# A change to a kernel

A Trainium2 kernel in raw Bass. Each change is traced through the code before it is run; then its result is given, and at the end why.

## The inputs

From the reference program:

~~~python
D_MODEL = 1024
BATCH = 1
SEQ = 1024
DEPTH = 2
DEC_BATCH = 1
DEC_SEQ = 64
PAST_LEN = 256
CHUNK = 64
Q_BLOCK = 128
N_EVEN = (DEPTH + 1) // 2
N_ODD = DEPTH // 2
HEAD_DIM = 64
H_A = 4
DK_A = HEAD_DIM
DV_A = 2 * HEAD_DIM
H_B = 8
DK_B = HEAD_DIM
H_C = D_MODEL // HEAD_DIM
C_PAST_CHUNKS = 8
C_BAND_PAST = C_PAST_CHUNKS * CHUNK
REL_CLIP = 256
D_FF = 4 * D_MODEL
NORM_EPS = 1e-6
A_QK = H_A * 2 * DK_A
A_V = H_A * DV_A
B_QK = H_B * DK_B
D_IN_EVEN = 2 * A_QK + A_V + 3 * B_QK + H_B
D_MIX = A_V + B_QK
NEG_INF = -1e30
kernel_name = 'hybrid_streaming_encoder_step'
_drawn_inputs = setup_inputs
def setup_inputs(seed: int = 0) -> dict:
    key = jax.random.key(seed)
    ks = jax.random.split(key, 32)
    def nrm(k, shape, scale=1.0):
        return scale * jax.random.normal(k, shape, jnp.float32)
    w_c = min(C_BAND_PAST, PAST_LEN)
    return {
        'x_prompt': nrm(ks[0], (BATCH, SEQ, D_MODEL)),
        'x_sample': nrm(ks[1], (DEC_BATCH, DEC_SEQ, D_MODEL)),
        'cache_a_k': nrm(ks[2], (N_EVEN, DEC_BATCH, PAST_LEN, H_A, 2 * DK_A)),
        'cache_a_v': nrm(ks[3], (N_EVEN, DEC_BATCH, PAST_LEN, H_A, DV_A)),
        'cache_b_k': nrm(ks[4], (N_EVEN, DEC_BATCH, PAST_LEN, H_B, DK_B)),
        'cache_b_v': nrm(ks[5], (N_EVEN, DEC_BATCH, PAST_LEN, H_B, DK_B)),
        'cache_b_logf': jax.nn.log_sigmoid(2.0 + nrm(ks[6], (N_EVEN, DEC_BATCH, PAST_LEN, H_B), 0.5)),
        'cache_c_k': nrm(ks[7], (N_ODD, DEC_BATCH, w_c, H_C, HEAD_DIM)),
        'cache_c_v': nrm(ks[8], (N_ODD, DEC_BATCH, w_c, H_C, HEAD_DIM)),
        'w_in_even': nrm(ks[9], (N_EVEN, D_MODEL, D_IN_EVEN), D_MODEL ** -0.5),
        'b_forget': 2.0 + nrm(ks[10], (N_EVEN, H_B), 0.1),
        'lam_q1': nrm(ks[11], (N_EVEN, DK_A), 0.1),
        'lam_k1': nrm(ks[12], (N_EVEN, DK_A), 0.1),
        'lam_q2': nrm(ks[13], (N_EVEN, DK_A), 0.1),
        'lam_k2': nrm(ks[14], (N_EVEN, DK_A), 0.1),
        'subln_g': 1.0 + nrm(ks[15], (N_EVEN, DV_A), 0.05),
        'w_out_even': nrm(ks[16], (N_EVEN, D_MIX, D_MODEL), D_MIX ** -0.5),
        'w_in_odd': nrm(ks[17], (N_ODD, D_MODEL, 3 * D_MODEL), D_MODEL ** -0.5),
        'rel_bias': nrm(ks[18], (N_ODD, H_C, 2 * REL_CLIP + 1), 0.5),
        'w_out_odd': nrm(ks[19], (N_ODD, D_MODEL, D_MODEL), D_MODEL ** -0.5),
        'g_pre_mix': 1.0 + nrm(ks[20], (DEPTH, D_MODEL), 0.05),
        'g_post_mix': 1.0 + nrm(ks[21], (DEPTH, D_MODEL), 0.05),
        'g_pre_ffn': 1.0 + nrm(ks[22], (DEPTH, D_MODEL), 0.05),
        'g_post_ffn': 1.0 + nrm(ks[23], (DEPTH, D_MODEL), 0.05),
        'w_ffn_up': nrm(ks[24], (DEPTH, D_MODEL, D_FF), D_MODEL ** -0.5),
        'w_ffn_down': nrm(ks[25], (DEPTH, D_FF, D_MODEL), D_FF ** -0.5),
    }
def setup_inputs(seed=0):
    import zlib
    import numpy as np
    out = dict(_drawn_inputs(seed))
    spreads = {}
    factors = {}
    for name, (base, spread) in spreads.items():
        noise = np.random.default_rng([zlib.crc32(name.encode()), seed]).standard_normal(out[name].shape)
        drawn = base * np.exp(spread * noise) if base else spread * noise
        out[name] = __import__('jax').numpy.asarray(drawn.astype(out[name].dtype))
    for name, factor in factors.items():
        out[name] = (out[name] * factor).astype(out[name].dtype)
    return out
~~~

## The kernel

This version passes the check below. Parts that the changes do not touch are left out, as marked.

~~~python
import concourse.bass as bass
from concourse import mybir
from contextlib import ExitStack, contextmanager
P = 128
D_MODEL, D_FF = 1024, 4096
KT_D = D_MODEL // P
N_PROMPT, N_SAMPLE, N_CACHE = 1024, 64, 256
TOK = N_PROMPT + N_SAMPLE
CHUNKS = [(0, 384), (384, 384), (768, 320)]
GROUPS = 8
FF_GROUPS = 8
KCOLS = N_PROMPT + N_CACHE + N_SAMPLE
# ... lines 13 to 36 left out
NEG = -1e30
# ... lines 38 to 54 left out
    def __init__(self, kind, layer, reps, per, units=0, att="", g0=0, proj=False, f=0, last=False, nxt=0):
        self.kind, self.layer, self.reps, self.per = kind, layer, reps, per
        self.units = units
        self.att, self.g0, self.proj = att, g0, proj
        self.f, self.last, self.nxt = f, last, nxt
        self.base, self.unit, self.loaded = {}, 0, 0
# ... lines 61 to 63 left out
        return sum(len(slot) for slot in self.slots[:max(s, 0)])
# ... lines 65 to 71 left out
        return max(k1 for k1 in self.blocks(self.spot(k)[0]) if k1 == k or self.tile(k1) // 4 == self.tile(k) // 4)
# ... lines 73 to 93 left out
FROM_ONE = ("S", "ttr", "T", "tA", "tD", "pv", "oe", "oa", "ot", "ost")
def make_sections():
# ... lines 96 to 112 left out
    for layer in (0, 1):
# ... lines 114 to 125 left out
        for f, reps in ((0, 1), (1, FF_GROUPS - 2), (FF_GROUPS - 1, 1)):
            last = f == FF_GROUPS - 1
            nxt = 4 if not last else 3 if layer == 0 else 0
            per = add(dict(D=36, evD=36, uhi=12, um=12, uu=12, whi=4 + nxt, wlo=4 + nxt), quad, stage_loads(range(nxt)))
            out.append(Section("FF", layer, reps, per, units=8, f=f, last=last, nxt=nxt))
    base, unit, loaded = add(dict(whi=4, wlo=4), quad, {name: 1 for name in FROM_ONE}), 0, 4
    for s in out:
        s.base, s.unit, s.loaded = dict(base), unit, loaded
# ... lines 134 to 139 left out
def section(kind, layer, last=False):
    return next(s for s in SECTIONS if s.kind == kind and s.layer == layer and (not last or s.last))
NORMS = {0: dict(pre=("pre_mix", 0)), 1: dict(post=("post_mix", 0), pre=("pre_ffn", 0)),
         2: dict(post=("post_ffn", 0), pre=("pre_mix", 1)), 3: dict(post=("post_mix", 1), pre=("pre_ffn", 1)),
         4: dict(post=("post_ffn", 1))}
JOBS = [(n, c, part) for n in range(5)
        for c, part in (((0, "post"), (0, "pre"), (1, "post"), (2, "post"), (1, "pre"), (2, "pre")) if n % 2 else
                        ((0, "post"), (1, "post"), (0, "pre"), (2, "post"), (1, "pre"), (2, "pre"))) if part in NORMS[n]]
GAINS = [(which, layer) for which in ("pre_mix", "post_mix", "pre_ffn", "post_ffn") for layer in (0, 1)]
def nth_of(n, c, part):
    return [j for j in JOBS if j[2] == part].index((n, c, part))
AFTER_OUT = {
    "act": dict(post_rq=(-7.3, 1.3, 5.5), pre_hi0=(-5.75, 2.75, 7.4), pre_sq0=(-5.25, 3.25, 7.9), pre_hi1=(-4.8, 3.7, 8.4),
# ... lines 153 to 159 stand in the diff
    "act": dict(post_rq=(1.05, 6.05, 11), pre_hi0=(2.5, 7.1, 12.5), pre_sq0=(2.9, 7.2, 12.9), pre_hi1=(3.5, 7.9, 13.5),
# ... lines 161 to 173 stand in the diff
def norm_pieces(engine, n, start, end):
    plan = AT_END if n == 4 else AFTER_OUT if n % 2 else AFTER_FF
    at = [(t, c, what) for what, ticks in plan[engine].items() for c, t in enumerate(ticks)]
    return [(c, what) for t, c, what in sorted(at) if start <= t < end]
SQUARES = {1: 2 * KT_D, 2: 3 * KT_D, 3: 2 * KT_D, 4: 3 * KT_D}
def squares_at(n, t=0):
    return sum(SQUARES[k] for k in range(1, n)) + t
# ... lines 181 to 187 left out
def build_program(nc, x_in, w_in, gains_in, subg_in, bf_in, lam_in, kcache, vcache, logf_cache, alibi, rel_bias,
# ... lines 189 to 192 left out
    with ctx:
# ... lines 194 to 202 left out
        XH, XL = own("XH", [P, 8 * TOK], f32r), own("XL", [P, 8 * TOK], f32r)
# ... lines 204 to 206 left out
        ident, mean = own("ident", [P, P]), own("mean", [P, P])
# ... lines 208 to 215 left out
        stats = own("stats", [P, 14])
# ... lines 217 to 220 left out
        XRES, _ = place("XRES", r, [P, 8 * TOK])
        U, _ = place("U", r, [P, 8 * TOK], f32r)
        ACC, z = place("ACC", r + xb, [P, 8 * TOK])
# ... lines 224 to 227 left out
        TS, _ = place("TS", z2, [P, 2, 384])
# ... lines 229 to 245 left out
        ZF, _ = place("ZF", f0, [8, KCOLS])
        FA, _ = place("FA", f0 + KCOLS * 4, [8, KCOLS])
        LF, f1 = place("LF", f0 + 4 * N_PROMPT * 4, [8, KCOLS])
# ... lines 249 to 253 left out
        NC, _ = place("NC", f0 - KCOLS * 4, [8, KCOLS])
# ... lines 255 to 261 left out
        ps = ctx.enter_context(nc.psum_tensor("ps", [P, 8, 512], f32))
        def semaphore(name):
            return ctx.enter_context(nc.semaphore("s_" + name))
        names = ("D evA evD "
# ... lines 266 to 269 left out
                 "ms rs on2 ot oa "
                 "ost os0 os1 os2 os3 ohi olo o7h o7l "
                 "uhi um uu").split()
# ... lines 273 to 279 stand in the diff
            if not isinstance(value, int) or value > 0:
                eng.wait_ge(sem[name], value)
        @contextmanager
# ... lines 283 to 288 left out
        def ct(buf, c, k, n=1):
            o, w = CHUNKS[c]
            return buf[:, 8 * o + k * w:8 * o + (k + n) * w]
        def gain(which, k):
            j = KT_D * GAINS.index(which) + k
            return G[:, j:j + 1]
# ... lines 295 to 298 left out
            eng.wait_ge(sem["rf"], JOBS.index((n, 2, "pre")) + 1)
# ... lines 300 to 327 left out
            sp.dma_start(G[:, :], gains_in).then_inc(sem["gain"], 16)
# ... lines 329 to 332 left out
            sp.dma_start(ct(XRES, 0, 4, 4), x_in[:, h:2 * h]).then_inc(sem["xi0"], 16)
# ... lines 334 to 351 left out
                        sp.wait_ge(sem["ps"], 3)
# ... lines 353 to 430 left out
                sp.wait_ge(sem["ya"], k // 2 + 1)
                sp.dma_start(y_out[:, 8 * o + k * w:8 * o + (k + 2) * w], ct(ACC, 2, k, 2)).then_inc(sem["yst"], 16)
            sp.wait_ge(sem["yst"], 64)
# ... lines 434 to 447 left out
            def norm(n, c, what):
                o, w = CHUNKS[c]
                cols = slice(8 * o, 8 * (o + w))
                if what == "post_load" and n in (2, 4):
                    pool.wait_ge(sem["D"], section("FF", n // 2 - 1, True).at(None, "D", 12 + (8 * (c + 1) if n == 2 else 0)))
                    pool.wait_ge(sem[f"xst{c}"], 16 * (n - 1))
                    dst = ct(XRES, c, 0, 8) if n == 2 else ct(XH, c, 0, 8).bitcast(f32)
                    pool.dma_start(dst, x_scr[n - 2][:, cols]).then_inc(sem[f"xl{c}"], 16)
                elif what == "post_a1":
                    pool.wait_ge(sem["xs"], 2 * nth_of(n, c, "post") + 2)
                    pool.wait_ge(sem[f"xl{c}"], 16 * n)
                    pool.tensor_tensor(ct(ACC, c, 4, 4), ct(XH, c, 4, 4).bitcast(f32), ct(ACC, c, 4, 4), ALU.subtract).then_inc(sem["xu"], 1)
                elif what == "post_store":
                    pool.wait_ge(sem["xu"], 2 * nth_of(n, c, "post") + 2)
                    if n == 4:
                        pool.dma_start(y_out[:, cols], ct(ACC, c, 0, 8)).then_inc(sem[f"xst{c}"], 16)
                    else:
                        pool.dma_start(x_scr[n - 1][:, cols], ct(XRES, c, 0, 8)).then_inc(sem[f"xst{c}"], 16)
# ... lines 466 to 471 left out
                pool.wait_ge(sem["sqo"], squares_at(n, t + 1))
                if first:
                    pool.tensor_copy(PSO[:, o:o + w], SQ[:, t % 2, 0:w]).then_inc(sem["sum"], 1)
                else:
                    pool.wait_ge(sem["sum"], squares_at(n, t))
                    pool.tensor_tensor(PSO[:, o:o + w], PSO[:, o:o + w], SQ[:, t % 2, 0:w], ALU.add).then_inc(sem["sum"], 1)
# ... lines 478 to 481 left out
            pool.wait_ge(sem["ps"], 3)
# ... lines 483 to 493 left out
                            pool.wait_ge(sem["flogf"], 2)
# ... lines 495 to 531 left out
                            pool.wait_ge(sem["S"], sec.at(None, "S"))
# ... lines 533 to 562 left out
        def _(act):
# ... lines 564 to 568 left out
            def norm(n, c, what):
                w = CHUNKS[c][1]
                h = int(what[-1]) if what[-1].isdigit() else 0
                if what.endswith("rq"):
                    j, cols = JOBS.index((n, c, what[:-3])), slice(CHUNKS[c][0], CHUNKS[c][0] + w)
                    act.wait_ge(sem["sta"], j + 1)
                    act.activation(RB[:, cols], ps[:, 6 + j % 2, 0:w], ACT.Abs_reciprocal_sqrt, bias=eps[:, 0:1], scale=2.0).then_inc(sem["zr"], 1)
                    act.wait_ge(sem["zr"], j + 1)
                    wait(act, "rf", j - 1)
                    act.activation(ZZH[:, j % 2, 0:w], RB[:, cols], ACT.Square).then_inc(sem["zs"], 1)
                    return
                if n == 0:
                    act.wait_ge(sem["gain"], 16)
                    act.wait_ge(sem["x0h" if (c, h) == (0, 0) else f"xi{c}"], 16)
                else:
                    act.wait_ge(sem["xu"], 2 * nth_of(n, c, "post") + h + 1)
                if what[:-1] == "pre_sq":
                    act.activation(ct(ACC, c, 4 * h, 4), ct(XRES, c, 4 * h, 4), ACT.Square).then_inc(sem["sqx"], 1)
                else:
                    for k in range(4 * h, 4 * h + 4):
                        ins = act.activation(ct(XH, c, k), ct(XRES, c, k), ACT.Copy, scale=gain(NORMS[n]["pre"], k))
                    ins.then_inc(sem["hh"], 1)
# ... lines 591 to 593 left out
            def square(n, t, src):
                wait(act, "sum", squares_at(n, t - 1))
# ... lines 596 to 600 left out
            act.activation(stats[:, 13:14], mean[:, 0:1], ACT.Copy)
            act.wait_ge(sem["gain"], 16)
            act.wait_ge(sem["x0q"], 16)
            for k in range(2):
                ins = act.activation(ct(XH, 0, k), ct(XRES, 0, k), ACT.Copy, scale=gain(("pre_mix", 0), k))
            ins.then_inc(sem["hq"], 1)
            act.wait_ge(sem["ld0"], 16)
            act.copy(WH[0][:, 0:4 * P], WS[0][:, 0:4 * P]).then_inc(sem["wha"], 1)
            act.wait_ge(sem["x0h"], 16)
            for k in range(2, 4):
# ... lines 611 to 617 stand in the diff
            norm(0, 0, "pre_sq1")
            hi_unit(first, None, 3, 3, 2, 0)
            norm(0, 1, "pre_hi0")
            norm(0, 1, "pre_hi1")
            norm(0, 1, "pre_sq0")
            norm(0, 1, "pre_sq1")
            norm(0, 0, "pre_rq")
            norm(0, 2, "pre_hi0")
            norm(0, 2, "pre_hi1")
            norm(0, 2, "pre_sq0")
            norm(0, 2, "pre_sq1")
            norm(0, 1, "pre_rq")
            act.wait_ge(sem["rbias"], 16)
            act.activation(RB1[:, 383:767], RB0[:, 129:513][:, ::-1], ACT.Copy, scale=-1.0).then_inc(sem["rel"], 1)
            act.activation(RB1[:, 767:768], RB0[:, 128:129], ACT.Copy, scale=-1.0).then_inc(sem["rel"], 1)
            act.activation(RB1[:, 0:383], RB0[:, 512:513].to_broadcast([16, 383]), ACT.Copy, scale=-1.0).then_inc(sem["rel"], 1)
            norm(0, 2, "pre_rq")
            act.wait_ge(sem["const"], 80)
            for sec in SECTIONS:
                if sec.kind == "T0":
                    if sec.layer == 0:
                        hi_unit(sec, None, 0, 0, 1, sec.at(None, "D", 9))
                        act.wait_ge(sem["lamdot"], 2)
                        act.activation(LP[:, :], LP[:, :], ACT.Exp).then_inc(sem["lamexp"], 1)
                        act.wait_ge(sem["fabs"], 1)
                        act.activation(FA[:, 0:TOK], FA[:, 0:TOK], ACT.Exp, scale=-1.0).then_inc(sem["fexp"], 1)
# ... lines 644 to 654 stand in the diff
                        norms_over(act, sec)
                        act.wait_ge(sem["lam"], 1)
                        act.wait_ge(sem["evD"], sec.base["evD"] - 2)
                        act.copy(Qh[:, 0:TOK], QT[:, :]).then_inc(sem["qkhi"], 1)
                        act.wait_ge(sem["evD"], sec.base["evD"] - 1)
                        act.wait_ge(sem["kc"], sec.base["kc"])
                        before = SECTIONS[SECTIONS.index(sec) - 1]
# ... lines 662 to 665 left out
                    with runs(act, sec) as i:
# ... lines 667 to 673 left out
                        def empty_turned(k):
# ... lines 675 to 678 left out
                            for dst, src in turned(kind, sec.order[k], sec.tile(k), 0):
                                ins = act.copy(dst, src)
# ... lines 681 to 692 left out
                        def last_output_hi(c):
                            t0, w = CHUNKS[c]
# ... lines 695 to 740 left out
                                    act.wait_ge(sem["S"], sec.at(i, "S", 18))
# ... lines 742 to 776 left out
                        square(1 + 2 * sec.layer, t, ps[:, (t + 2) % 6, 0:w]).then_inc(sem["sqo"], 1)
# ... lines 778 to 785 left out
                else:
                    with runs(act, sec) as i:
# ... lines 788 to 798 left out
                        def gains(t):
                            for v in (2 * t, 2 * t + 1):
                                act.wait_ge(sem["sqo"], squares_at(2 + 2 * sec.layer, v + 1))
                                acc = ct(ACC, t // 4, v % 8)
# ... lines 803 to 810 left out
                                square(2 + 2 * sec.layer, v, ct(ACC, c, v % 8)).then_inc(sem["sqo"], 1)
# ... lines 812 to 823 left out
        def _(dve):
            def factor(j, c, k):
                w = CHUNKS[c][1]
                return ps[:, 6 + j % 2:7 + j % 2, 0:w].to_broadcast([P, k, w])
            def norm(n, c, what):
                part, step = what.split("_")
# ... lines 830 to 832 left out
                if step == "red0":
                    dve.wait_ge(sem["sqx"], 2 * nth_of(n, c, "pre") + 2)
                    dve.tensor_tensor(ct(ACC, c, 0, 4), ct(ACC, c, 0, 4), ct(ACC, c, 4, 4), ALU.add).then_inc(sem["tr"], 1)
                elif step == "red1":
                    k = nth_of(n, c, "pre")
                    dve.wait_ge(sem["tr"], 2 * k + 1)
                    dve.tensor_tensor(ct(ACC, c, 0, 2), ct(ACC, c, 0, 2), ct(ACC, c, 2, 2), ALU.add).then_inc(sem["tr"], 1)
                    if k:
                        dve.wait_ge(sem["sta"], [m for m, job in enumerate(JOBS) if job[2] == "pre"][k - 1] + 1)
                    dve.wait_ge(sem["tr"], 2 * k + 2)
                    dve.tensor_tensor(PSX[:, 0:w], ct(ACC, c, 0), ct(ACC, c, 1), ALU.add).then_inc(sem["ps"], 1)
                elif step == "st":
                    dve.wait_ge(sem["zs"], j + 1)
                    bank = ps[:, 6 + j % 2, 0:w]
                    dve.scalar_tensor_tensor(out=bank, in0=bank, scalar=0.5 * EPS, in1=ZZH[:, j % 2, 0:w],
                                             op0=ALU.add, op1=ALU.mult).then_inc(sem["nu"], 1)
# ... lines 849 to 866 stand in the diff
                    dve.wait_ge(sem["gn"], 24 + 8 * c + 4 * h + 4)
                    acc = ct(ACC, c, 4 * h, 4).rearrange("p (k w) -> p k w", k=4)
                    dve.tensor_tensor(acc, acc, factor(j, c, 4), ALU.mult).then_inc(sem["xs"], 1)
                elif n == 4 and step in ("a0", "a1"):
                    h, k0 = int(step[1]), nth_of(n, c, "post")
                    dve.wait_ge(sem["xs"], 2 * k0 + h + 1)
                    dve.wait_ge(sem[f"xl{c}"], 16 * n)
                    dve.tensor_tensor(ct(ACC, c, 4 * h, 4), ct(XH, c, 4 * h, 4).bitcast(f32), ct(ACC, c, 4 * h, 4), ALU.subtract).then_inc(sem["xu"], 1)
                elif step in ("x0", "x1"):
                    h, k0 = int(step[1]), nth_of(n, c, "post")
                    dve.wait_ge(sem["rf"], j + 1)
                    if n % 2:
                        dve.wait_ge(sem["evA"], section("OUT", n // 2).at(None, "evA", (0, 12, 16)[c]))
                    else:
                        dve.wait_ge(sem["gn"], 24 * (n // 2 - 1) + 8 * c + 4 * h + 4)
                    if n % 2 and c == 0:
                        for k in range(4 * h, 4 * h + 4):
                            ins = dve.scalar_tensor_tensor(out=ct(ACC, c, k), in0=oc0(k), scalar=gain(NORMS[n]["post"], k),
                                                           in1=ps[:, 6 + j % 2, 0:w], op0=ALU.mult, op1=ALU.mult)
                    else:
                        acc = ct(ACC, c, 4 * h, 4).rearrange("p (k w) -> p k w", k=4)
                        ins = dve.tensor_tensor(acc, acc, factor(j, c, 4), ALU.mult)
                    ins.then_inc(sem["xs"], 1)
                    dve.wait_ge(sem["xs"], 2 * k0 + h + 1)
                    dve.wait_ge(sem[f"xl{c}"], 16 * n)
                    dve.tensor_tensor(ct(XRES, c, 4 * h, 4), ct(XRES, c, 4 * h, 4), ct(ACC, c, 4 * h, 4), ALU.subtract).then_inc(sem["xu"], 1)
                elif step in ("lo", "lo0", "lo1"):
                    for h in range(2) if step == "lo" else (int(step[2]),):
                        dve.wait_ge(sem["hh"], 2 * nth_of(n, c, "pre") + h + 1)
                        for k in range(4 * h, 4 * h + 4):
                            ins = dve.scalar_tensor_tensor(out=ct(XL, c, k), in0=ct(XRES, c, k), scalar=gain(NORMS[n]["pre"], k),
                                                           in1=ct(XH, c, k).bitcast(f32), op0=ALU.mult, op1=ALU.subtract)
                        ins.then_inc(sem["hl"], 1)
            def norm_at(n, tick):
                for c, what in norm_pieces("dve", n, tick, tick + 1):
# ... lines 902 to 907 stand in the diff
                dve.wait_ge(sem["sum"], squares_at(n, 22))
                dve.tensor_tensor(PSO[:, o:o + w], PSO[:, o:o + w], PSX[:, 0:w], ALU.add).then_inc(sem["sum"], 2)
            def scaled(n, c):
                dve.wait_ge(sem["rf"], JOBS.index((n, c, "pre")) + 1)
            def empty_qkv(c, u, bank):
                t0, w = CHUNKS[c]
                if u == 0:
                    dve.scalar_tensor_tensor(out=QT[:, t0:t0 + w], in0=bank[:, 0:w], scalar=0.125, in1=RB[:, t0:t0 + w],
                                             op0=ALU.mult, op1=ALU.mult).then_inc(sem["evD"], 1)
                elif u == 1 and c < 2:
                    dve.scalar_tensor_tensor(out=KT[:, t0:t0 + w], in0=bank[:, 0:w], scalar=-1.0, in1=RB[:, t0:t0 + w],
                                             op0=ALU.mult, op1=ALU.mult).then_inc(sem["evD"], 1)
                elif u == 1:
                    dve.scalar_tensor_tensor(out=KT[:, t0:N_PROMPT], in0=bank[:, 0:N_PROMPT - t0], scalar=-1.0, in1=RB[:, t0:N_PROMPT],
# ... lines 922 to 929 left out
            dve.wait_ge(sem["gain"], 16)
            def low_weights(n, u):
                dve.wait_ge(sem["whi"], n + 1)
                wait(dve, "wlo", n)
                dve.tensor_tensor(WL[u][:, :], WS[STAGE[u]][:, :], WH[u][:, :].bitcast(f32), ALU.subtract).then_inc(sem["wlo"], 1)
            def statistics(c, what):
                for step in what.split():
                    norm(0, c, "pre_" + step)
            def low_first(k0):
                dve.wait_ge(sem["hh" if k0 else "hq"], 1)
                for k in range(k0, k0 + 2):
                    ins = dve.scalar_tensor_tensor(out=ct(XL, 0, k), in0=ct(XRES, 0, k), scalar=gain(("pre_mix", 0), k),
                                                   in1=ct(XH, 0, k).bitcast(f32), op0=ALU.mult, op1=ALU.subtract)
                ins.then_inc(sem["hl" if k0 else "lq"], 1)
                half = slice(2 * k0 * P, 2 * k0 * P + 4 * P)
                dve.wait_ge(sem["whi" if k0 else "wha"], 1)
                dve.tensor_tensor(WL[0][:, half], WS[0][:, half], WH[0][:, half].bitcast(f32), ALU.subtract)\
# ... lines 947 to 953 stand in the diff
            low_weights(3, 3)
            statistics(1, "lo0 lo1 red0 red1")
            statistics(0, "st")
            statistics(2, "lo")
            dve.wait_ge(sem["const"], 80)
            dve.tensor_scalar(subg[:, :], subg[:, :], 1.0 - LAM_INIT, None, ALU.mult).then_inc(sem["lam"], 1)
            for sec in SECTIONS:
                if sec.kind == "T0" and sec.layer == 0:
                    def empty_start(s):
                        c = s // 4
                        t0, w = CHUNKS[c]
# ... lines 965 to 981 left out
                    for k in range(2):
                        dve.tensor_tensor_reduce(out=LQ[:, 2 * k, :], in0=LQ[:, 2 * k, :], in1=LQ[:, 2 * k + 1, :],
                                                 scale=1.0, scalar=0.0, op0=ALU.mult, op1=ALU.add,
# ... lines 985 to 987 left out
                    dve.tensor_scalar(ZF[:, 0:TOK], ZF[:, 0:TOK], bF[:, 0:1], None, ALU.add).then_inc(sem["fz"], 1)
                    dve.wait_ge(sem["fz"], 1)
                    dve.scalar_tensor_tensor(out=FA[:, 0:TOK], in0=ZF[:, 0:TOK], scalar=-1.0, in1=ZF[:, 0:TOK],
                                             op0=ALU.mult, op1=ALU.max).then_inc(sem["fabs"], 1)
                    low_weights(sec.loaded, 0)
                    empty_start(9)
                    dve.wait_ge(sem["lamexp"], 1)
                    dve.tensor_tensor(nlam[:, :], LP[:, 1:2], LP[:, 0:1], ALU.subtract).then_inc(sem["lam"], 1)
# ... lines 996 to 1005 stand in the diff
                            dve.wait_ge(sem["D"], sec.at(None, "D", s + 1))
                            scaled(2, s // 3)
                            empty_qkv(s // 3, s % 3, ps[:, s % 6, :])
                    def pieces(c, what):
# ... lines 1010 to 1016 stand in the diff
                    pieces(2, "post_x0")
                    empty_next(1)
                    pieces(2, "post_x1 pre_lo0 pre_lo1")
                    pieces(1, "pre_red0 pre_red1")
                    empty_next(2)
# ... lines 1022 to 1030 stand in the diff
                        dve.wait_ge(sem["flogf"], 2)
                        dve.wait_ge(sem["zz"], 1)
                        dve.tensor_tensor_scan(NC[:, t0:t1], ZZ[:, t0:t1], LF[:, t0:t1], 0.0, ALU.add, ALU.add).then_inc(sem["fscan"], 1)
                    def low_queries(n):
                        dve.wait_ge(sem["qkhi"], n)
                        dve.tensor_tensor(Ql[:, 0:TOK], QT[:, :], Qh[:, 0:TOK].bitcast(f32), ALU.subtract).then_inc(sem["qklo"], 1)
                    def low_keys(n):
                        dve.wait_ge(sem["qkhi"], n)
                        dve.tensor_tensor(Kl[:, :], KT[:, :], Kh[:, :].bitcast(f32), ALU.subtract).then_inc(sem["qklo"], 1)
                    if sec.g0 % GROUPS == 0:
# ... lines 1041 to 1043 left out
                        low_queries(sec.base.get("qkhi", 0) + 1)
                        low_keys(sec.base.get("qkhi", 0) + 2)
                        dve.wait_ge(sem["D"], sec.base["D"])
# ... lines 1047 to 1055 stand in the diff
                        def scores(k, m):
                            _, _, n, b0 = block_of(kind, sec.order[k])
                            s, o = sec.spot(k)[0], P * sec.tile(k)
                            q, bank, at = sec.score(k, m), 2 + 2 * m + o // 512, o % 512
                            dve.wait_ge(sem["ttr"], sec.at(i, "ttr", 2 * k + m))
                            dve.wait_ge(sem["S"], sec.at(i, "S", 2 * sec.bank_until(k) + m + 1))
                            dve.memset(hold[:, :], 0.0)
                            nb = banks_of(n)
                            dve.tensor_tensor_reduce(
                                out=PR[:, s % 2, m, o:o + n].rearrange("p (b w) -> p b w", b=nb), in0=ps[:, bank:bank + nb, at:at + n // nb],
                                in1=BIAS[:, 0 if kind == "A" else m, b0:b0 + n].rearrange("p (b w) -> p b w", b=nb), scale=1.0, scalar=3.0e38,
                                op0=ALU.add, op1=ALU.min, accum_out=NM[:, q:q + 1]).then_inc(sem["ttr"], 1)
                        def empty_turned(k):
# ... lines 1069 to 1071 left out
                            for dst, src in turned(kind, sec.order[k], sec.tile(k), 1):
                                ins = dve.tensor_copy(dst, src)
# ... lines 1074 to 1140 left out
                        for s in range(len(sec.slots) + 2):
# ... lines 1142 to 1169 left out
                            if not sec.proj and s in (4, 8, 10):
                                c = (s - 3) // 3
                                t0, w = CHUNKS[c]
                                dve.wait_ge(sem["o7h"], sec.at(i, "o7h", c + 1))
                                dve.tensor_tensor(ct(XL, c, 7), OT[:, t0:t0 + w], ct(XH, c, 7).bitcast(f32), ALU.subtract)\
# ... lines 1175 to 1183 left out
                            if sec.proj and s == len(sec.slots):
                                low_unit(1)
                                if kind != "A":
# ... lines 1187 to 1192 stand in the diff
                        wait(dve, "red", 3 * sec.layer + (0, 2, 1, 0, 0)[k])
                        out = ct(ACC, 0, 0, k) if k > 1 else PSO[:, 0:CHUNKS[0][1]]
                        dve.tensor_tensor(out, ct(ACC, 0, 0, k), ct(ACC, 0, k, k), ALU.add).then_inc(sem["red"], 1)
                    for t in range(16):
                        norm_at(1 + 2 * sec.layer, t - OUT_TICK)
                        if t >= 12:
                            low_weights(sec.loaded + t - 8, t - 12)
                elif sec.kind == "FF":
                    with runs(dve, sec) as i:
                        for t in range(12):
# ... lines 1203 to 1213 left out
                            dve.tensor_tensor(TS[:, t % 2, 0:w], TU[:, t % 2, 0:w], TU[:, t % 2, 0:w], ALU.mult).then_inc(sem["um"], 1)
                            dve.wait_ge(sem["um"], sec.at(i, "um", t + 1))
                            dve.wait_ge(sem["uhi"], sec.at(i, "uhi", t + 1))
                            dve.tensor_tensor(ct(U, c, 4 + u), TS[:, t % 2, 0:w], ct(U, c, u).bitcast(f32), ALU.subtract)\
# ... lines 1218 to 1220 left out
                        for t in range(12):
                            c, u = t // 4, t % 4
                            w = CHUNKS[c][1]
                            for v in (2 * t, 2 * t + 1):
                                dve.wait_ge(sem["D"], sec.at(i, "D", 12 + v + 1))
                                acc = ct(ACC, c, 2 * u + v % 2)
                                if sec.f == 0:
                                    dve.tensor_copy(acc, ps[:, v % 6, 0:w]).then_inc(sem["evD"], 1)
# ... lines 1229 to 1238 stand in the diff
                        for tick in range(NORM_ON, LAST_TICK + 1):
                            norm_at(4, tick)
        @block.tensor
        def _(pe):
            def norm(n, c, what):
                part, step = what.split("_")
                w, j = CHUNKS[c][1], JOBS.index((n, c, part))
                if step == "stat":
                    if part == "post":
                        src = PSO[:, CHUNKS[c][0]:CHUNKS[c][0] + w]
                        if n % 2 and c == 0:
                            pe.wait_ge(sem["red"], 3 * (n // 2 + 1))
                        else:
                            pe.wait_ge(sem["sum"], squares_at(n, (0, 12, 16)[c] if n % 2 else 8 * (c + 1)))
                    else:
                        src = PSX[:, 0:w]
                        pe.wait_ge(sem["ps"], nth_of(n, c, "pre") + 1)
                    if j >= 2 and JOBS[j - 2][2] == "post":
                        pe.wait_ge(sem["xs"], 2 * nth_of(*JOBS[j - 2]) + 2)
                    else:
                        wait(pe, "rf", j - 1)
                    pe.matmul(ps[:, 6 + j % 2, 0:w], mean[:, :], src, start=True, stop=True).then_inc(sem["sta"], 1)
# ... lines 1261 to 1268 left out
            def step(bank, c, slot, n=None, tick=None):
                for m in range(N_MM):
                    if n is not None and m % 6 == 0:
                        norm_until(n, tick - 1 + m / N_MM)
                    ins = product(bank, CHUNKS[c][1], c, slot, 0, m, XH, KT_D, (XL, 0))
# ... lines 1274 to 1278 left out
                pe.wait_ge(sem["hl"], 2 * nth_of(n, c, "pre") + 2)
# ... lines 1280 to 1282 left out
            for sec in SECTIONS:
                if sec.kind == "T0":
                    if sec.layer == 0:
                        at = {(2, 12): 0, (6, 0): 1, (8, 0): 2}
                        for s in range(12):
# ... lines 1288 to 1290 left out
                            elif s >= 6:
# ... lines 1292 to 1294 left out
                            for m in range(N_MM):
                                if (s, m) in at:
                                    norm(0, at[s, m], "pre_stat")
                                if (s, m) == (0, 0):
                                    pe.wait_ge(sem["lq"], 1)
                                    pe.wait_ge(sem["wla"], 1)
                                elif (s, m) == (0, 6):
# ... lines 1302 to 1307 stand in the diff
                                if (s, m) == (11, 0):
                                    pe.wait_ge(sem["rf"], 3)
                                ins = product(ps[:, s % 6 if s < 11 else 7, :], CHUNKS[c][1], c, u, 0, m, XH, KT_D, (XL, 0))
                            ins.then_inc(sem["D"], 1)
                    for s in range(9 if sec.layer == 1 else 0):
# ... lines 1313 to 1318 left out
                        if s == 8:
                            norm_until(2, NORM_ON + 8, 0.25)
                            pe.wait_ge(sem["rf"], JOBS.index((2, 1, "pre")) + 1)
# ... lines 1322 to 1324 left out
                elif sec.kind == "ATT":
                    kind = sec.att
                    if sec.g0 % GROUPS == 0:
                        pe.wait_ge(sem["rf"], JOBS.index((2 * sec.layer, 2, "pre")) + 1)
                    with runs(pe, sec) as i:
                        def emptied(k):
                            wait(pe, "tA", sec.at(i, "tA", k))
                            wait(pe, "tD", sec.at(i, "tD", min(k, sec.per["tD"])))
# ... lines 1333 to 1364 left out
                                        ins.then_inc(sem["S"], 1)
# ... lines 1366 to 1388 left out
                        def outputs(k):
# ... lines 1390 to 1397 left out
                            for n, (o, v, t) in enumerate(tiles):
                                ends = dict(start=n == 0, stop=n == len(tiles) - 1)
                                if kind == "A":
                                    ins = pe.matmul(ps[:, 6, c:c + P], PT[0:v, 0, a + o // P, :], V[0:v, t, :], **ends)
                                    continue
                                for m in range(2):
                                    f = slice(64 * m, 64 * m + 64)
                                    ins = pe.matmul(ps[f, 6, c:c + P], V[0:v, t, f], PT[0:v, m, a + o // P, :], **ends)
# ... lines 1406 to 1413 left out
                        for s in range(len(sec.slots) + 2):
                            p0, turn_at, p1 = slot_products(sec.pace, s)
                            for p in range(p0, p1 + 1):
# ... lines 1417 to 1438 left out
                                        if c == 0:
                                            weights(sec, i, u)
                                else:
# ... lines 1442 to 1448 stand in the diff
                                        weights(sec, i, t)
                                    if t == 0 and m % 3 == 0:
                                        o = m // 3
                                        name = "olo" if o < 7 else "o7l"
                                        pe.wait_ge(sem[name], sec.at(i, name, o + 1 if o < 7 else 1))
                                ins = product(ps[:, bank, :], CHUNKS[c][1], c, u, 0, m, XH, KT_D, (XL, 0))
                                if m == N_MM - 1:
                                    ins.then_inc(sem["D"], 1)
# ... lines 1457 to 1459 left out
                elif sec.kind == "OUT":
# ... lines 1461 to 1583 left out
~~~

## The check

Each version is built for the chip and then run in the instruction-level simulator with its race detector on. The run must end, and the outputs must be finite and agree with the reference within bounds. A version can fail by a data race, a semaphore race, a deadlock, NaN or inf, wrong values, a read of memory that it has not written, or a refusal by the build. The simulator fills memory that was never written with NaN and refuses most reads of bytes that still belong to an earlier tile.

## Change 1, to the kernel above

~~~diff
--- before.py
+++ after.py
@@ -153,7 +153,7 @@
                 pre_sq1=(-4.3, 4.2, 8.9), pre_rq=(-0.3, 8.3, 12.1)),
     "dve": dict(post_st=(-6.9, 1.5, 6.0), post_x0=(-6.75, 2.0, 6.4), post_x1=(-5.75, 2.75, 7.4), pre_lo0=(-4.75, 3.75, 8.4),
                 pre_lo1=(-4.1, 4.95, 8.5), pre_red0=(-4.2, 6.05, 9.2), pre_red1=(-4.15, 6.1, 9.25), pre_st=(-0.05, 8.7, 12.6)),
-    "pe": dict(post_stat=(-7.75, 0.75, 5.5), pre_stat=(-0.5, 8.25, 12)),
+    "pe": dict(post_stat=(-7.75, 0.75, 5.5), pre_stat=(-0.5, 8.25, 12.5)),
     "pool": dict(post_store=(-4.9, 3.6, 8)),
 }
 AFTER_FF = {
@@ -161,13 +161,13 @@
                 pre_sq1=(3.9, 8.5, 13.9), pre_rq=(8.3, 14.9, 15.7)),
     "dve": dict(post_st=(2.05, 6.6), post_x0=(2.5, 6.9), post_x1=(3.5, 7.9), pre_lo0=(4.5,), pre_lo1=(4.6,),
                 pre_red0=(6.2,), pre_red1=(6.25,), pre_st=(8.8,)),
-    "pe": dict(post_stat=(0.75, 6, 10.75), pre_stat=(7.75, 14.4, 15.3)),
+    "pe": dict(post_stat=(0.75, 6.4, 10.75), pre_stat=(8, 14.4, 15.3)),
     "pool": dict(post_load=(0, 4, 8), post_store=(3.95, 8.5, 14)),
 }
 AT_END = {
-    "act": dict(post_rq=(1.2, 6.05, 9.2)),
-    "dve": dict(post_st=(1.7, 6.6, 9.05), post_m0=(1.75, 6.9, 9.75), post_a0=(1.8, 8.1, 9.8), post_m1=(2.75, 9.1, 10.75), post_a1=(2.8, 99, 10.8)),
-    "pe": dict(post_stat=(0.75, 5.75, 8.75)),
+    "act": dict(post_rq=(1.2, 5.05, 9.2)),
+    "dve": dict(post_st=(1.7, 6.6, 9.05), post_m0=(1.75, 6.9, 9.75), post_a0=(1.8, 7.1), post_m1=(2.75, 8.1, 9.8), post_a1=(2.8,)),
+    "pe": dict(post_stat=(0.75, 5.5, 8.75)),
     "pool": dict(post_load=(-2.9, -2.8, -2.7), post_store=(3.6, 9.5), post_a1=(99, 9.3)),
 }
 LAST_TICK = 13
@@ -273,7 +273,7 @@
         sem = {n: semaphore(n) for n in names}
         sem.update({n: semaphore(n) for n in (
             "x0q hq lq wha wla fin x0h xi0 xi1 xi2 evG zz sq0 red xl0 xl1 xl2 xst0 xst1 xst2 "
-            "sqo sum sqx tr ps sta zr zs nu rf gn ym ya yst xs xu hh hl").split()})
+            "sqo sum sqx tr ps sta zr zs nu rf gn ym ya yst xs xu hh hl hm lm").split()})
         sem.update({n: semaphore(n) for n in "gain const pad ones fz fabs fexp flog fl flogf fscan fst fnc lamdot lamexp lam rbias rel rels toep vb".split()})
         block = ctx.enter_context(nc.Block())
         def wait(eng, name, value):
@@ -611,7 +611,12 @@
                 ins = act.activation(ct(XH, 0, k), ct(XRES, 0, k), ACT.Copy, scale=gain(("pre_mix", 0), k))
             ins.then_inc(sem["hh"], 1)
             act.copy(WH[0][:, 4 * P:], WS[0][:, 4 * P:]).then_inc(sem["whi"], 1)
-            norm(0, 0, "pre_hi1")
+            act.wait_ge(sem["xi0"], 16)
+            for k in range(4, 8):
+                ins = act.activation(ct(XH, 0, k), ct(XRES, 0, k), ACT.Copy, scale=gain(("pre_mix", 0), k))
+                if k == 5:
+                    ins.then_inc(sem["hm"], 1)
+            ins.then_inc(sem["hh"], 1)
             hi_unit(first, None, 1, 1, 1, 0)
             hi_unit(first, None, 2, 2, 1, 0)
             norm(0, 0, "pre_sq0")
@@ -644,11 +649,11 @@
                         act.wait_ge(sem["fexp"], 1)
                         act.activation(FA[:, 0:TOK], FA[:, 0:TOK], ACT.Ln, bias=1.0).then_inc(sem["flog"], 1)
                     for s in range(9 if sec.layer == 1 else 0):
-                        if s == 6:
-                            act.activation(stats[:, 13:14], mean[:, 0:1], ACT.Exp)
                         if s in (6, 7):
                             hi_unit(sec, None, s - 6, s - 6, 1, sec.at(None, "D", s + 1))
                         norm_at(2, NORM_ON + s)
+                        if s == 6:
+                            act.activation(stats[:, 13:14], mean[:, 0:1], ACT.Exp)
                 elif sec.kind == "ATT":
                     kind = sec.att
                     if sec.g0 % GROUPS == 0:
@@ -849,18 +854,17 @@
                     dve.wait_ge(sem["nu"], j + 1)
                     dve.scalar_tensor_tensor(out=bank if part == "post" else RB[:, cols], in0=bank, scalar=-1.5, in1=RB[:, cols],
                                              op0=ALU.add, op1=ALU.mult).then_inc(sem["rf"], 1)
-                elif (n, c) == (4, 2) and step in ("m0", "a0", "m1", "a1"):
-                    if step == "m0":
-                        dve.wait_ge(sem["rf"], j + 1)
-                        dve.wait_ge(sem["gn"], 48)
-                        dve.wait_ge(sem["xl2"], 16 * n)
-                    k = 4 * int(step[1])
-                    if step[0] == "m":
-                        for k1 in (k, k + 2):
-                            acc = ct(ACC, c, k1, 2).rearrange("p (k w) -> p k w", k=2)
-                            dve.tensor_tensor(acc, acc, factor(j, c, 2), ALU.mult).then_inc(sem["ym"], 1)
-                            dve.wait_ge(sem["ym"], k1 // 2 + 1)
-                            dve.tensor_tensor(ct(ACC, c, k1, 2), ct(XH, c, k1, 2).bitcast(f32), ct(ACC, c, k1, 2), ALU.subtract).then_inc(sem["ya"], 1)
+                elif (n, c) == (4, 2) and step == "m0":
+                    dve.wait_ge(sem["rf"], j + 1)
+                    dve.wait_ge(sem["gn"], 48)
+                    for k in range(0, 8, 2):
+                        acc = ct(ACC, c, k, 2).rearrange("p (k w) -> p k w", k=2)
+                        dve.tensor_tensor(acc, acc, factor(j, c, 2), ALU.mult).then_inc(sem["ym"], 1)
+                elif (n, c) == (4, 2) and step == "m1":
+                    dve.wait_ge(sem["xl2"], 16 * n)
+                    for k in range(0, 8, 2):
+                        dve.wait_ge(sem["ym"], k // 2 + 1)
+                        dve.tensor_tensor(ct(ACC, c, k, 2), ct(XH, c, k, 2).bitcast(f32), ct(ACC, c, k, 2), ALU.subtract).then_inc(sem["ya"], 1)
                 elif n == 4 and step in ("m0", "m1"):
                     h = int(step[1])
                     dve.wait_ge(sem["rf"], j + 1)
@@ -902,6 +906,8 @@
                     norm(n, c, what)
             def last_squares(n):
                 o, w = CHUNKS[2]
+                if n == 2:
+                    dve.wait_ge(sem["sta"], JOBS.index((n, 0, "pre")) + 1)
                 dve.wait_ge(sem["sqo"], squares_at(n, 24))
                 dve.tensor_tensor(PSX[:, 0:w], SQ[:, 0, 0:w], SQ[:, 1, 0:w], ALU.add).then_inc(sem["fin"], 1)
                 dve.wait_ge(sem["fin"], n // 2)
@@ -947,7 +953,16 @@
                     .then_inc(sem["wlo" if k0 else "wla"], 1)
             low_first(0)
             low_first(2)
-            statistics(0, "lo1")
+            for k in range(4, 8):
+                if k == 4:
+                    dve.wait_ge(sem["hm"], 1)
+                elif k == 6:
+                    dve.wait_ge(sem["hh"], 2)
+                ins = dve.scalar_tensor_tensor(out=ct(XL, 0, k), in0=ct(XRES, 0, k), scalar=gain(("pre_mix", 0), k),
+                                               in1=ct(XH, 0, k).bitcast(f32), op0=ALU.mult, op1=ALU.subtract)
+                if k == 5:
+                    ins.then_inc(sem["lm"], 1)
+            ins.then_inc(sem["hl"], 1)
             low_weights(1, 1)
             low_weights(2, 2)
             statistics(0, "red0 red1")
@@ -996,10 +1011,6 @@
                     dve.wait_ge(sem["lam"], 2)
                     dve.tensor_scalar(nlam[:, :], nlam[:, :], -LAM_INIT, None, ALU.add).then_inc(sem["lam"], 1)
                     empty_start(10)
-                    dve.wait_ge(sem["flog"], 1)
-                    for t0, t1, to in ((0, N_PROMPT, 0), (N_PROMPT, TOK, N_PROMPT + N_CACHE)):
-                        dve.scalar_tensor_tensor(out=LF[:, to:to + t1 - t0], in0=ZF[:, t0:t1], scalar=0.0, in1=FA[:, t0:t1],
-                                                 op0=ALU.min, op1=ALU.subtract).then_inc(sem["flogf"], 1)
                 elif sec.kind == "T0":
                     def empty_next(*steps):
                         for s in steps:
@@ -1010,7 +1021,6 @@
                         for step in what.split():
                             norm(2, c, step)
                     pieces(1, "pre_lo0")
-                    last_squares(2)
                     pieces(1, "pre_lo1")
                     pieces(2, "post_st")
                     empty_next(0)
@@ -1022,9 +1032,9 @@
                     pieces(2, "pre_red0")
                     pieces(1, "pre_st")
                     pieces(2, "pre_red1")
-                    empty_next(3)
+                    empty_next(3, 4, 5)
                     pieces(2, "pre_st")
-                    empty_next(4, 5, 6, 7)
+                    empty_next(6, 7)
                 elif sec.kind == "ATT":
                     kind = sec.att
                     def scan(t0, t1):
@@ -1047,9 +1057,11 @@
                         empty_qkv(2, 2, ps[:, 7, :])
                         if sec.layer:
                             low_weights(sec.loaded - 3, 0)
-                        low_weights(sec.loaded - 2, 1)
-                        low_weights(sec.loaded - 1, 2)
                         if sec.layer == 0:
+                            dve.wait_ge(sem["flog"], 1)
+                            for t0, t1, to in ((0, N_PROMPT, 0), (N_PROMPT, TOK, N_PROMPT + N_CACHE)):
+                                dve.scalar_tensor_tensor(out=LF[:, to:to + t1 - t0], in0=ZF[:, t0:t1], scalar=0.0, in1=FA[:, t0:t1],
+                                                         op0=ALU.min, op1=ALU.subtract).then_inc(sem["flogf"], 1)
                             scan(N_PROMPT, KCOLS)
                             dve.wait_ge(sem["rels"], 16)
                     with runs(dve, sec) as i:
@@ -1187,6 +1199,8 @@
                                     low_keys(sec.at(i, "qkhi", 4))
                             for t in ended:
                                 empty_dense(t)
+                            if sec.g0 % GROUPS == 0 and s < 2:
+                                low_weights(sec.loaded - 2 + s, 1 + s)
                 elif sec.kind == "OUT":
                     dve.wait_ge(sem["sq0"], 2 * (sec.layer + 1))
                     for k in (4, 2, 1):
@@ -1229,10 +1243,12 @@
                                 else:
                                     dve.wait_ge(sem["evD"], sec.at(i, "evD", v + 1 - 24))
                                     dve.tensor_tensor(acc, ps[:, v % 6, 0:w], acc, ALU.add).then_inc(sem["evD"], 1)
-                            if sec.last and (sec.layer, t) == (1, 11):
-                                last_squares(4)
-                            if sec.last and 9 <= t and t - 9 < sec.nxt:
+                            if sec.last and t == 11:
+                                last_squares(2 + 2 * sec.layer)
+                            if sec.last and 9 <= t and t - 9 < sec.nxt and (sec.layer, t) != (0, 11):
                                 low_weights(sec.loaded + 4 + t - 9, t - 9)
+                            if sec.last and (sec.layer, t) == (0, 10):
+                                low_weights(sec.loaded + 6, 2)
                             if sec.last:
                                 norm_at(2 + 2 * sec.layer, t - 3)
                     if sec.last and sec.layer == 1:
@@ -1302,6 +1318,8 @@
                                     pe.wait_ge(sem["hl"], 1)
                                 elif (s, m) == (0, 12):
                                     weights(sec, None, u)
+                                    pe.wait_ge(sem["lm"], 1)
+                                elif (s, m) == (0, 18):
                                     pe.wait_ge(sem["hl"], 2)
                                 elif u == 0 and m % 12 == 0:
                                     pe.wait_ge(sem["hl"], 2 * c + 1 + m // 12)
@@ -1442,7 +1460,7 @@
                                     c, u, bank = 0, t % 4, (0, 1, 7)[t % 3]
                                     if m == 0 and t < 3:
                                         pe.wait_ge(sem["evD"], sec.at(i, "evD"))
-                                        emptied(1)
+                                        emptied(1 if t else 0)
                                     elif m == 0:
                                         pe.wait_ge(sem["evA"], sec.at(i, "evA", t - 2))
                                     if m == 0:
~~~

### Trace

1. The hunks, in order.
- Tick tables: PE `pre_stat` c=2 in `AFTER_OUT` 12→12.5; PE in `AFTER_FF` c=1 post 6→6.4, c=0 pre 7.75→8; `AT_END` times change on ACT, DVE and PE.
- New semaphores `hm`, `lm`.
- ACT start: `pre_hi1` for chunk 0 is written out, with `hm` after k=5.
- ACT T0 layer 1: the dummy `Exp` into `stats[:, 13:14]` follows `norm_at`.
- DVE (4,2): four multiplies in `m0`, four subtracts in `m1`; `a0` and `a1` vanish (`ym`, `ya`, ACC, XH).
- `last_squares(2)` gains a wait on `sta` and moves from T0 to FF t=11 (PSX, PSO, SQ).
- DVE start: `lo1` is written out, with `lm`.
- The LF computation moves from T0 to the start of ATT (`flogf`).
- T0 layer 1: `empty_next(3, 4, 5)` precedes `pre_st` of chunk 2.
- `low_weights` 1 and 2 move into ATT slots 0 and 1; in FF of layer 0 unit 2 moves to t=10.
- PE start: waits on `lm` at m=12 and `hl` 2 at m=18.
- PE last group: `emptied(1 if t else 0)`.

2. Does the prologue split cover every read? ACT waits `xi0` 16, which fills XRES k=4..7, and `gain` was waited for earlier. It writes XH 4,5 and raises `hm`=1, then XH 6,7 and raises `hh` to 2. DVE waits `hm` 1 before XL 4,5, raises `lm`, waits `hh` 2 before XL 6,7, then `hl` goes 1→2. PE handles three products per k (`o = m // 3` elsewhere), so m=12..17 is k=4,5 under `lm`, and m=18..23 is k=6,7 under `hl` 2. The later `hl` wait `2 * c + 1 + m // 12` still sees two increments per chunk. ACT increments sit on in-order completions. Closed by `pe.wait_ge(sem["lm"], 1)`.

3. Can (4,2) lose an ordering? `m0` waits `rf` and `gn` 48, then multiplies pairs k=0,2,4,6 with `ym` 1..4. `m1` waits `xl2` 64 and then `ym` 1,2,3,4 before each subtract, giving `ya` 1..4. SP waits `ya` k//2+1 for the same pairs. ACC pairs are disjoint, and operands are SBUF plus at most one PSUM factor. Ticks 9.75 and 9.8 lie under `LAST_TICK` 13. The short tuples drop only c=2. Chunk 1 has `a0` at 7.1 after `m0` 6.9, `m1` at 8.1, and Pool `a1` waits on `xs` 2k+2. Those counts are unchanged.

4. Does ACT `post_rq` at 5.05, ahead of PE's 5.5, lock? PE's statistic needs sixteen squares of chunks 0 and 1, through Pool's `sum`. Chunk 0 already pairs eight squares with an ACT tick of 1.2; chunk 1 is four ticks later, so tick 5 has the same distance. DVE uses tick t-3; if ACT does too, tick 5 is t=8, after squares v≤15. PE's down products need `evD`, which DVE supplies from `D`. No edge back to ACT's next work appears.
The 12.1 against 12.5 in `AFTER_OUT` has the same form; PE's bank reuse nearby is in left-out code, with no printed dependency closing a ring.

5. `last_squares(2)` at FF t=11: what of PSX? `red1` of (2,0) at 6.25 runs at DVE t=9 and writes PSX, which PE reads for `pre_stat`. The new wait on `sta` index+1 orders that read before the overwrite. Is it reachable? PE's piece at tick 8 needs `ps` (raised at t=9) and, since JOBS[j-2] is (2,0,post), `xs` from `post_x1` at 3.5 (t=6). The PE products v=22,23 need earlier `evD` values, present by t=8. If PE only reaches tick 8 in T0 step 0, it needs unit 0 weights (t=9) and `hl` of chunk 0 (ticks 4.5 and 4.6), all already given. `sqo` 24 needs ACC from `evD` at t=11, which is emitted above `last_squares`. ACT's own possible block at `pre_rq` 8.3 waits on the same `sta`. That ring opens.
`fin` becomes 1 then 2, and `sum` +2 follows Pool's 22. Later `red1` of chunk 1 overwrites PSX after the PSO add in DVE order. Its `tr` and `sta` waits remain.

6. Why the t=10 pull of unit 2: would it stall? DVE waits `whi` loaded+7 before `evD` of v=22,23. ACT's third high half needs the old WH unit free by `D`, which PE reaches with `evD` through v=21. If ACT emits it only after squaring v=22,23, a ring exists. ACT's order there is left out, so this stays unproved.

7. T0 layer 1: `empty_next(3, 4, 5)` waits `D` to 6 and `rf` of (2,1,pre), supplied by `pieces(1, "pre_st")` just above. Units 6,7 need `rf` of (2,2,pre), whose `pre_st` still precedes them. PE's steps 3..5 do not need chunk 2's factor. ACT at s=6 waits `D` of step 6, in bank 0, emptied long before; its `pre_rq` 15.7 then feeds `pre_st`. The `Exp` move writes only a private stats column on one engine; any table reload is placed by the compiler.

8. LF move: `flog` from ACT is waited for, then two writes raise `flogf` to 2, before `scan(N_PROMPT, KCOLS)`, which itself waits `flogf` 2. LF starts at f0+16384 bytes; FA ends at f0+10752, so no overlap. Before it DVE now waits on `qkhi` and `D`, from ACT and PE. Pool's `wait_ge(sem["flogf"], 2)` stands in partly left-out code; whether `kc` depends on Pool after it cannot be seen. Whether anything overwrites ZF or FA earlier is likewise not printed.

9. `low_weights` in ATT: `loaded - 2 + s`, unit `1 + s` gives (loaded-2,1) and (loaded-1,2), the same numbers as before, in order after `loaded-3`. The call is inside `runs(dve, sec)` and uses a constant n: it is right only if the section with g0%8==0 has one repetition. `make_sections` for ATT is left out. With several repetitions, `wlo` would get extra increments. PE must also not need unit 1 before slot 0's scores; a first step of unit 0 (24 products) comes first, and pacing is hidden.

10. `emptied(1 if t else 0)`: t=0 goes to bank 0. Before, the turned value tiles had to be copied out. Now only earlier repetitions' tiles are required, while t=1,2 (banks 1 and 7) keep `emptied(1)`. If a value tile is turned into bank 0 and t=0 follows it, this would be a race. The bank of each turned tile is in left-out lines. The different argument for t=0 alone fits a bank that the turned value tiles do not use, without proving it.

11. Weighing: every printed count and wait balances. The open places are hidden section repetitions, ACT's FF order and the banks of the turned value tiles. The riskiest new access is the earlier overwrite of PSX, closed by `dve.wait_ge(sem["sta"], JOBS.index((n, 0, "pre")) + 1)`. The forecast is a pass, with a race on bank 0 or a stall as the next possibilities.

Verdict before the run: it passes the check (chance of passing: 66 in 100).

### Result

The version passed the check.

## Why change 1 passed

A near version failed with a data race:

~~~text
RaceCondition: Single-core race (core 0)
WRITE(PSX_82) without proper synchronization with prior op READ(PSX_82) which is PE instruction #8806, but this WRITE is only synchronized with PE instructions through #8799.
Prior Instruction I-12705 :  PE Matmult wait:S[s_xs]>=8 out=[dt.float32@ps_set+3584:[[4096, 128], [1, 384]]] in=[dt.float32@PSX_82_set:[[384, 128], [1, 384]], dt.float32@mean_63_set:[[128, 128], [1, 128]]] start_tensor_calc=True stop_tensor_calc=True tile_size=(128, 128) tile_position=(0, 0)  update:S[s_sta]++1
[cut]
~~~

From that version to this one:

~~~diff
--- before.py
+++ after.py
@@ -907,4 +907,6 @@
             def last_squares(n):
                 o, w = CHUNKS[2]
+                if n == 2:
+                    dve.wait_ge(sem["sta"], JOBS.index((n, 0, "pre")) + 1)
                 dve.wait_ge(sem["sqo"], squares_at(n, 24))
                 dve.tensor_tensor(PSX[:, 0:w], SQ[:, 0, 0:w], SQ[:, 1, 0:w], ALU.add).then_inc(sem["fin"], 1)
~~~

The likeliest break is the earlier overwrite of `PSX`. `last_squares(2)` now runs inside FF at `t == 11`, ahead of that iteration's `norm_at(2 + 2 * sec.layer, t - 3)`. In the old T0 place it came after the DVE tick-8 piece `pre_st=(8.8,)`. That piece waits `zs`, which ACT raises only after its own wait on `sta`, so PE's read was already over.

The near version lacks only the added wait. Its message names a PE matmul that waits `s_xs` >= 8, reads 384 columns of `PSX` with `mean`, and writes from element 3584. That is `pre_stat` of (2, 0): its index in `JOBS` is 11, the bank is 6 + 11 % 2 = 7, 7 * 512 = 3584, and `JOBS[9]` is (2, 0, "post") with `nth_of` 3, giving 2 * 3 + 2 = 8. The message does not print the writing instruction. The one added wait stands directly before the `PSX` write in `last_squares`, and the next `PSX` write, `red1` of chunk 1, has its own `sta` wait, so the unordered write is the one in `last_squares`.

The line `dve.wait_ge(sem["sta"], JOBS.index((n, 0, "pre")) + 1)` waits for 12, an increment carried by that matmul. The rule comes from the message and from the skill pages on independent engines: a write must wait on the completion of another engine's earlier read.

The trace in hindsight. The forecast was right. Step 5 decided it: it found the read by PE, the overwrite, and the wait between them, and checked that the wait can be met. The near run confirms that this wait is needed. One remark in step 3 is false as written: the short tuples do not drop only c=2, since `post_a1=(2.8,)` also drops the c=1 entry 99. That entry lay beyond `LAST_TICK` 13 and never ran, so nothing follows from it. Step 6 rested on ACT's left-out order, step 8 on left-out Pool and `kc` lines, step 9 on the hidden repetitions and pacing, and step 10 on the hidden banks of the turned value tiles; step 4 assumed ACT's tick offset. The pass settles for the simulator that none of these gives a stall, a race or a wrong count. It does not show why, and chip behaviour is not run.

To carry over. When a write to a shared scratch such as `PSX` moves ahead of other work in one engine's order, find which wait in the skipped work had ordered it after another engine's read, and check that a reachable wait which orders it after that read, directly or through another engine, replaces it.
